# A change to a kernel

A Trainium2 kernel in raw Bass. Each change is traced through the code before it is run; then its result is given, and at the end why.

## The inputs

From the reference program:

~~~python
D_MODEL = 2048
BATCH = 1
SEQ = 512
DEPTH = 1
DEC_BATCH = 8
DEC_SEQ = 8
PAST_LEN = 2048
PAGE_SIZE = 128
ATT_WIDTH = D_MODEL // 2
SSM_WIDTH = D_MODEL - ATT_WIDTH
HEAD_DIM = 128
N_ATT_HEADS = ATT_WIDTH // HEAD_DIM
SSM_GROUP = 16
N_SSM_GROUPS = SSM_WIDTH // SSM_GROUP
SSM_STATE = 64
D_FF = 4 * D_MODEL
Q_BLOCK = 128
ALPHA = (2 * DEPTH) ** 0.25
BETA = (8 * DEPTH) ** -0.25
LN_EPS = 1e-5
N_MOD = 6
IN_COLS = 3 * ATT_WIDTH + N_ATT_HEADS + SSM_WIDTH
SCALE = HEAD_DIM ** -0.5
FORGET_BIAS_LO = 2.0
FORGET_BIAS_HI = 10.0
kernel_name = "fox_s5_parallel_heads_deepnorm_adaln_step"
~~~

The reference program's inputs, by name, type and shape:

~~~text
x_prompt: float32 [1, 512, 2048]
x_sample: float32 [8, 8, 2048]
c_prompt: float32 [1, 2048]
c_sample: float32 [8, 2048]
cache_k: float32 [1, 160, 128, 8, 128]
cache_v: float32 [1, 160, 128, 8, 128]
cache_logf: float32 [1, 160, 128, 8]
state_ssm_re: float32 [1, 8, 64, 64]
state_ssm_im: float32 [1, 8, 64, 64]
page_table: int32 [8, 16]
w_ada: float32 [1, 2048, 12288]
b_ada: float32 [1, 12288]
w_in: float32 [1, 2048, 4104]
b_f: float32 [1, 8]
w_o: float32 [1, 2048, 2048]
a_re: float32 [1, 64, 64]
a_im: float32 [1, 64, 64]
log_dt: float32 [1, 64]
b_re: float32 [1, 64, 64, 16]
b_im: float32 [1, 64, 64, 16]
c_re: float32 [1, 64, 16, 64]
c_im: float32 [1, 64, 16, 64]
d_skip: float32 [1, 64, 16]
w_glu: float32 [1, 64, 16, 32]
b_glu: float32 [1, 64, 32]
ln1_g: float32 [1, 2048]
ln1_b: float32 [1, 2048]
w_up: float32 [1, 2048, 8192]
w_down: float32 [1, 8192, 2048]
ln2_g: float32 [1, 2048]
ln2_b: float32 [1, 2048]
~~~

## The kernel

This version passes the check below. Parts that the changes do not touch are left out, as marked.

~~~python
import math
from contextlib import ExitStack
import concourse.bass as bass
from concourse import mybir
ALU = mybir.AluOpType
ACT = mybir.ActivationFunctionType
AX = mybir.AxisListType
F32 = mybir.dt.float32
F32R = mybir.dt.float32r
I32 = mybir.dt.int32
P = 128
D = 2048
KC = D // P
SEQ = 512
NB = 8
NQ = 8
NS = NB * NQ
NT = SEQ // P
TILES = NT + 1
# ... lines 20 to 25 left out
G = 64
GC = 16
NST = 64
T = 8
NCH = SEQ // T
NJ = NCH + NB
GP = G // 2
# ... lines 33 to 47 left out
GK = 2
CW = 512
# ... lines 50 to 61 left out
def program(nc, a, o):
    with ExitStack() as ctx:
        base = 16512
        end = 229368
        def at(name, shape, off, dt=F32):
            n = 4
            for s in shape[1:]:
                n *= s
# ... lines 70 to 77 stand in the diff
                  "s_done": ("p_s", 32), "n_acc": ("p_acc", 8), "n_ev": ("p_n", 32), "mx": ("lf_w", 1),
                  "d_const": ("hsel", 1), "totl": ("lf_e", 1), "offs": ("f_acc", 1), "D": ("lg", 1),
                  "D_out": ("v_out", 64), "exp": ("p_T", 32), "pt_t": ("p_t", 32), "pt_ev": ("kout", 8),
                  "o_n": ("kturn", 8), "o_T": ("tokT", 3), "o_ev": ("lfT", 1), "z2": ("lfo", 1),
# ... lines 82 to 91 stand in the diff
            return REUSED[name][1] if name in REUSED else 0
        def S(name):
            if name in REUSED:
                name = REUSED[name][0]
            if name not in sems:
                sems[name] = ctx.enter_context(nc.semaphore(name))
            return sems[name]
# ... lines 99 to 106 left out
        W0 = 20224
# ... lines 108 to 138 left out
        R0 = X0 + 73728
# ... lines 140 to 191 left out
        def split_act(e, g, gl, first, hid):
# ... lines 193 to 195 left out
            nc.scalar.activation(whi[gl % NW][:, :, :], rawt(g)[:, :, :], ACT.Copy).then_inc(S("w_hi"), 1)
        def split_dve(e, g, gl):
            e.wait_ge(S("w_hi"), g + 1)
            nc.vector.tensor_tensor(wlo[gl % NW][:, :, :], rawt(g)[:, :, :],
                                    whi[gl % NW][:, :, :].bitcast(F32), ALU.subtract).then_inc(S("w_lo"), 1)
# ... lines 201 to 204 left out
        def pe_chunk(e, c, g0, gl0, kinds, nk, hi, lo, sm, free, after=None, need=None, close=True, end=None,
                     tiles=range(TILES), where=bank):
# ... lines 207 to 237 left out
        def norm_dve(e, own, name, src, t, wait, rnd=0, dst=None, st=None):
# ... lines 239 to 261 left out
        def norm2_act(e, t, rnd):
            r = tile_rows(t)
            v = (rstd[0:r, 0:1], soft[0:r, 6:7])[rnd - 1]
            e.wait_ge(S("a_var"), TILES + 2 * t + rnd)
# ... lines 266 to 269 left out
        def turn_pe(e, name, src, t, rnd=0, only=None):
            e.wait_ge(S(name + "_xn"), TILES * rnd + t + 1)
# ... lines 272 to 286 left out
        def turn_keep(e, t):
            for i, (tt, q) in enumerate(GROUPS):
# ... lines 289 to 296 left out
                nc.scalar.activation(dst, src, ACT.Copy).then_inc(S("a_val"), 1)
        def modulate(e, own, j):
# ... lines 299 to 309 left out
            sh = modT[:, ks, 1:1 + NB].unsqueeze(3).to_broadcast(shape)
            own(nc.vector.tensor_tensor(v, v, sc, ALU.mult))
            nc.vector.tensor_tensor(v, v, sh, ALU.add).then_inc(S("m_val"), 1)
            for k in (4 * j + 1, 4 * j + 3):
                e.wait_ge(S("m_hi"), k + j + 1)
                nc.vector.tensor_tensor(xlo[:, k, :], xv[:, k, :], xhi[:, k, :].bitcast(F32),
                                        ALU.subtract).then_inc(S("m_low"), 1)
            e.wait_ge(S("m_hi"), 5 * j + 5)
            nc.vector.tensor_tensor(xsm[:, ks, NS:2 * NS], xsv[:, ks, :], xsm[:, ks, 0:NS].bitcast(F32),
                                    ALU.subtract).then_inc(S("m_low"), 1)
        def modulate_high(e, j):
            for k in range(4 * j, 4 * j + 4):
                e.wait_ge(S("m_val"), k + j + 1)
                nc.scalar.activation(xhi[:, k, :], xv[:, k, :], ACT.Copy).then_inc(S("m_hi"), 1)
            e.wait_ge(S("m_val"), 5 * j + 5)
            ks = slice(4 * j, 4 * j + 4)
            nc.scalar.activation(xsm[:, ks, 0:NS], xsv[:, ks, :], ACT.Copy).then_inc(S("m_hi"), 1)
        def modulate_low(e, k):
            e.wait_ge(S("m_hi"), k + k // 4 + 1)
            nc.gpsimd.tensor_tensor(xlo[:, k, :], xv[:, k, :], xhi[:, k, :].bitcast(F32),
                                    ALU.subtract).then_inc(S("m_lo"), 1)
        def turn_rows(e, own, name, shift):
            for i, (t, q) in enumerate(GROUPS):
# ... lines 333 to 340 left out
                sh = modT[:, shift * KC + 8 * q:shift * KC + 8 * q + 8, 1:1 + NB]
# ... lines 342 to 364 left out
        def turn_act(e, name, i):
            e.wait_ge(S(name + "_val"), NGR + i + 1)
            nc.scalar.activation(turn_dst(i, 0), turn_src(i), ACT.Copy).then_inc(S(name + "_hi"), 1)
        def turn_pool(e, name, i):
            e.wait_ge(S(name + "_hi"), i + 1)
            nc.gpsimd.tensor_tensor(turn_dst(i, 1), turn_src(i), turn_dst(i, 0).bitcast(F32),
                                    ALU.subtract).then_inc(S(name + "_lo"), 1)
# ... lines 372 to 376 left out
        ADB0 = [16 * len(range(3 + i, ADA1 * KC // GK, 6)) for i in range(3)]
# ... lines 378 to 444 left out
        def ada_slot(e, x):
# ... lines 446 to 450 left out
            for q in (2 * ph, 2 * ph + 1) if x < NGP else ():
                g = (n - ADA1) * NGC + q
                e.wait_ge(S(f"adb_full{g % 3}"), ADB0[g % 3] + 16 * (g // 3) + 16)
# ... lines 454 to 475 left out
        def p_sp(e):
            e.wait_ge(S("w_used"), NGT)
            e.wait_ge(S("fcum"), 1)
            for r in (0, 32):
                e.dma_start(nraw[r:r + H, :], nfc[:, 0:SEQ]).then_inc(S("bf_in"), 16)
# ... lines 481 to 511 left out
        def p_pool(e):
# ... lines 513 to 517 left out
            for k in range(8):
                e.dma_start(u_d[k * P:k * P + P, :, NCH:NJ], usb[:, k, :, :]).then_inc(S("usb_out"), 16)
# ... lines 520 to 523 left out
            for t in range(NT):
                e.wait_ge(S("kout"), 2 * t + 2)
                e.dma_start(o["k_prompt"][0, 0, t * P:t * P + P].rearrange("s h d -> s (h d)"),
                            kout[t][:, :]).then_inc(S(f"k_out{t % 2}"), 16)
# ... lines 528 to 533 left out
            sh = [P, GP, GC]
# ... lines 535 to 544 left out
            e.wait_ge(S("cc"), 2)
            for i in range(2):
                done = ("Y_re", "Y_im")[i]
                for k in range(2):
                    gs = slice(GH * k, GH * k + GH)
                    sh = [P, GH, T, GC]
# ... lines 551 to 556 left out
                    nc.gpsimd.tensor_tensor(y, y, ytmp[:, :, :, :], (ALU.add, ALU.subtract)[i]).then_inc(S(done), 1)
                    e.wait_ge(S(done), k + 1)
        def p_pe(e):
# ... lines 560 to 596 left out
            def values(h):
                e.wait_ge(S("p_T"), 4 * h + 4)
                if h >= 1:
                    e.wait_ge(S("cc"), 2)
# ... lines 601 to 635 left out
            for h in range(H):
# ... lines 637 to 639 left out
                if h == 1:
                    e.wait_ge(S("c_raw"), 256)
# ... lines 642 to 647 left out
        def p_dve(e):
# ... lines 649 to 656 left out
            e.wait_ge(S("bf_in"), 48)
# ... lines 658 to 660 left out
            nc.vector.tensor_tensor(nhl[lo, :], nraw[lo, :], nhl[lo, :].bitcast(F32), ALU.subtract).then_inc(
# ... lines 662 to 705 left out
        def p_act(e):
            def keys(n):
                t, hh = n // 2, n % 2
                e.wait_ge(S("kturn"), n + 1)
                nc.scalar.activation(kout[t][:, hh * 512:hh * 512 + 512], ps[6 + n % 2][:, :], ACT.Copy).then_inc(
# ... lines 711 to 728 left out
            def turned(h, tiles):
                for i in tiles:
                    n = 4 * h + i
                    e.wait_ge(S("p_t"), n + 1)
                    nc.scalar.activation(pT[h % 2][:, 0:i + 1, i * P:i * P + P],
                                         ps[4 + i % 2][:, 0:(i + 1) * P].rearrange("p (k n) -> p k n", n=P),
                                         ACT.Copy).then_inc(S("p_T"), 1)
            exps(0, range(NT))
            shares(0)
            for h in range(H):
# ... lines 739 to 749 left out
                if h == 1:
                    for i in range(2):
# ... lines 752 to 754 left out
                        nc.scalar.activation(cc[:, i], cT, ACT.Copy, scale=(1.0, -1.0)[i]).then_inc(S("cc"), 1)
                if h == H - 1:
                    e.wait_ge(S("powers"), 1)
                    nc.scalar.activation(ps[3][:, :], PR[:, :, :, :].rearrange("p i g t -> p (i g t)"), ACT.Copy).then_inc(
                        S("prp"), 1)
                e.wait_ge(S("p_acc"), h + 1)
                nc.scalar.activation(qT[:, h, :], ps[6 + h % 2][:, :], ACT.Copy).then_inc(S("p_o"), 1)
        kpad_d = scratch("kpad_d", (G, GC, 15 * GC))
        zs_d = scratch("zs_d", (AW, T, NJ))
        GH = GP // 2
        NX = GP // 2
        Y = [at(f"Y{i}", [P, GP, T + 1, GC], W0 + 18432 * i) for i in range(2)]
# ... lines 767 to 773 stand in the diff
        Hd = at("Hd", [P, 2, GP, NJ], W0 + 92160)
        craw = at("craw", [P, 2, 4, P], W0 + 36864)
        Kst = at("Kst", [32, GP, T * GC], W0 + 92160)
        Kbd = at("Kbd", [P, 2, GP, 32], W0 + 75776)
        zt = at("zt", [P, 8, 112], W0 + 83968)
        U = at("U", [P, G, NJ], W0 + 55296)
# ... lines 780 to 783 left out
        wbd = at("wbd", [P, 8, 2, P], W0 + 110592)
        zg = at("zg", [P, 8, T * NJ], W0 + 55296)
        Hst = at("Hst", [P, NCH + 1, 2, GP], R0 + 16384)
        bb = at("bb", [P, 2, GP, GC], W0 + 111104)
        bt = at("bt", [P, 2, GP, GC], W0 + 40960)
        cc = at("cc", [P, 2, GP, GC], W0 + 115200)
        Mb = [at(f"Mb{i}", [P, 8, P], R0 + 33280 + 4096 * i) for i in range(3)]
        P9 = at("P9", [P, T + 1, 2, GP], R0 + 49664)
        PR = at("PR", [P, 2, GP, T], R0 + 56064)
        hs = at("hs", [P, 2, NB, GP], R0 + 47616)
        prm = at("prm", [P, 16, GP], R0 + 51968)
        rt = at("rt", [P, 2, 2, GP], R0 + 54016)
        prmr = at("prmr", [GP, 2, P], R0 + 54528)
        h0 = at("h0", [P, 2, NB, GP], R0 + 45568)
        bgi = at("bgi", [8, 2, 8, GC], R0 + 58112)
        bgT = at("bgT", [P, 2, 8], R0 + 59392)
        d32 = at("d32", [32, GP], R0 + 59776)
        d32i = at("d32i", [GP, 32], R0 + 59904)
        ldi = at("ldi", [1, G], R0 + 60032)
# ... lines 803 to 808 stand in the diff
        XP = 8
        GLN = T * NJ // 2
# ... lines 811 to 817 stand in the diff
        GR = GK0 + 14
        assert GR + 4 == NGC * (ADA - ADA1)
        def adw_buf(g):
            return adw[g % 3] if g < GR else adx[g - GR]
# ... lines 822 to 825 left out
        K_TURN = {3: ADA2 + 1, 7: ADA2 + 2}
        K_MOD = {4: ADA2 + 1}
        def adw_load(e, g):
# ... lines 829 to 835 stand in the diff
                e.wait_ge(S("ada_g"), p - 1)
            if g < GR:
                e.wait_ge(S(f"adb_full{g % 3}"), ADB0[g % 3] + 16 * (g // 3) + 16)
            for k2 in range(GK):
                k = q * GK + k2
# ... lines 841 to 853 left out
        def adw_part(e, p):
            e.wait_ge(S("ada_used"), NGC * (p + 1))
            nc.scalar.activation(gparw[p % 2][:, :], ps[4 + p % 2][:, :], ACT.Copy).then_inc(S("ada_g"), 1)
# ... lines 857 to 872 left out
        def s_sp(e):
            p_done(e)
            for g in range(GW, GW + 3):
                adw_load(e, g)
            for i, n in enumerate(["state_ssm_re", "state_ssm_im"]):
                for k in range(2):
                    e.dma_start(h0r[:, i, k, :], a[n][0, 4 * k:4 * k + 4].rearrange(
                        "b (gp r) n -> (b gp) (r n)", r=2)).then_inc(S("prm_in"), 16)
            for g in range(GW + 3, GW + 8):
                adw_load(e, g)
# ... lines 883 to 897 stand in the diff
                for t in range(T):
                    e.dma_start(zs_d[256 * q:256 * q + 256].rearrange("(g e) t j -> t e g j", e=GC)[t],
                                Z[t * GC:t * GC + GC, 16 * q:16 * q + 16, :]).then_inc(S("z_out"), 16)
            def z_load(q):
                e.wait_ge(S("z_out"), 128 * q + 128)
                e.wait_ge(S("y_acc"), 4 * q + 4)
                e.dma_start(zg[:, 2 * q:2 * q + 2, :], zs_d[256 * q:256 * q + 256].rearrange(
                    "(k f) t j -> f k (t j)", f=P)).then_inc(S("zg_in"), 16)
            for b in range(8):
# ... lines 907 to 910 left out
                for s in range(T):
                    w = (T - 1 - s) * GC
                    e.dma_start(Mb[b % 3][s * GC:s * GC + GC, :, :],
# ... lines 914 to 920 stand in the diff
                                        a["w_glu"][0][:, :, i * GC:(i + 1) * GC].rearrange(
                                            "(k r) c e -> r c k e", r=8)[r]).then_inc(S("wbd"), 16)
                if b == 4:
# ... lines 924 to 929 left out
            for i, n in enumerate(["ssm_re", "ssm_im"]):
# ... lines 931 to 933 left out
                e.dma_start(o[n + "_prompt"][0, 0].rearrange("(gp r) n -> gp (r n)", r=2),
                            hout[0:GP, i, 2, :]).then_inc(S("st_out"), 16)
# ... lines 936 to 943 left out
            e.wait_ge(S("zg_in"), 64)
            e.wait_ge(S("st_out"), 96)
        def s_pe(e):
            p_done(e)
            def turn(b):
                e.wait_ge(S("X_re"), b + 1)
                e.wait_ge(S("X_im"), b + 1)
# ... lines 951 to 957 left out
            def inputs(b):
# ... lines 959 to 970 left out
                mm.then_inc(S("s_acc"), 1)
# ... lines 972 to 985 left out
            e.wait_ge(S("Kbd"), 1)
            e.wait_ge(S("s_prm"), 1)
            e.wait_ge(S("Y_re"), 2)
            e.wait_ge(S("Y_im"), 2)
            for b in range(8):
                if b >= 2:
                    e.wait_ge(S("K_ev"), b - 1)
                for q in range(4):
                    gp = 4 * b + q
                    acc = ps[6 + b % 2]
                    nc.tensor.matmul(acc[0:32, q * P:q * P + P], Kbd[:, 0, gp, :], Y[0][:, gp, 0:T, :], start=True,
                                     stop=False)
                    nc.tensor.matmul(acc[0:32, q * P:q * P + GC], dd[:, gp, :], eye16[:, :], start=False, stop=False,
                                     skip_group_check=True)
                    mm = nc.tensor.matmul(acc[0:32, q * P:q * P + P], Kbd[:, 1, gp, :], Y[1][:, gp, 0:T, :],
                                          start=False, stop=True)
                mm.then_inc(S("K_acc"), 1)
                if b < 7:
                    adw_pe(e, GK0 + 2 * b)
# ... lines 1005 to 1012 stand in the diff
            e.wait_ge(S("ada_g"), ADA - 1)
            e.wait_ge(S("ada_m"), ADA - 1)
            def states():
                e.wait_ge(S("hs"), 1)
                for i in range(2):
                    for k in range(2):
                        nc.tensor.transpose(ps[0][:, (2 * i + k) * P:(2 * i + k + 1) * P],
# ... lines 1020 to 1026 stand in the diff
                if b >= 2:
                    e.wait_ge(S("gelu"), 2 * b - 2)
                for q in range(4):
                    gp = 4 * b + q
                    acc = [ps[2 + 2 * (b % 2) + r][:, q * NJ:q * NJ + NJ] for r in range(2)]
# ... lines 1032 to 1034 left out
                    for i in range(2):
                        for r in range(2):
                            rp = slice(r * 64, r * 64 + 64)
                            mm = nc.tensor.matmul(acc[r], Y[i][rp, gp, 1:T + 1, :], Hd[rp, i, gp, :], start=False,
# ... lines 1039 to 1041 left out
            def gates(q):
                e.wait_ge(S("zg_in"), 16 * q + 16)
                if q == 0:
                    e.wait_ge(S("ada_m"), ADA)
                    e.wait_ge(S("wbd"), 256)
# ... lines 1047 to 1068 left out
        def s_pool(e):
            own = owns["pool"]
            p_done(e)
            e.dma_start(pageid[:, :], a["page_table"].rearrange("b (k o) -> (b k) o", o=1)).then_inc(S("pageid"), 16)
            e.dma_start(pages[:, :], a["page_table"].rearrange("(o b) k -> o (b k)", o=1)).then_inc(S("pages_in"), 16)
            nc.gpsimd.memset(zt[:, :, :], 0.0).then_inc(S("zt"), 1)
# ... lines 1075 to 1086 stand in the diff
            e.wait_ge(S("D_out"), B("D_out") + 16)
            e.wait_ge(S("y_acc"), 16)
            bias(e, 0)
        def x_part(e, own, b):
            gs = slice(2 * b, 2 * b + 2)
            sh = [P, 2, T, GC]
            side = b < XP
            tab = ps[3][:, :].rearrange("p (i g t) -> p i g t", i=2, g=GP) if side else PR
            pr, pi = (tab[:, k, gs, :].unsqueeze(3).to_broadcast(sh) for k in (0, 1))
            mid = [ps[2][:, i * 256:i * 256 + 256].rearrange("p (q t c) -> p q t c", q=2, t=T) if side else
                   (xtmp, xtmp2)[i][:, :, :, :] for i in (0, 1)]
            br, bi = (bb[:, k, gs, :].unsqueeze(2).to_broadcast(sh) for k in (0, 1))
# ... lines 1099 to 1101 left out
            if b:
                e.wait_ge(S("X_im"), b)
# ... lines 1104 to 1107 left out
            nc.vector.tensor_tensor(xr_, xr_, mid[0], ALU.subtract).then_inc(S("X_re"), 1)
            nc.vector.tensor_tensor(xi_, xi_, mid[1], ALU.add).then_inc(S("X_im"), 1)
# ... lines 1110 to 1127 left out
        V = nc.vector
# ... lines 1129 to 1178 left out
        def prm_powers(e, own):
            for k in range(2, T + 1):
                sh = [P, 2, GP]
# ... lines 1182 to 1188 left out
        def s_dve(e):
# ... lines 1190 to 1194 left out
            e.wait_ge(S("prp"), B("prp") + 1)
# ... lines 1196 to 1199 left out
            for b in range(2, NX):
                x_part(e, own, b)
            e.wait_ge(S("Kbd0"), 1)
            for r in range(2):
                ins = V.tensor_copy(Kbd[r * 64:r * 64 + 64, :, :, r * GC:r * GC + GC], bb[r * 64:r * 64 + 64])
            ins.then_inc(S("Kbd"), 1)
            e.wait_ge(S("Y_re"), 2)
            e.wait_ge(S("Y_im"), 2)
            e.wait_ge(S("eye16"), 1)
            dsh = [32, GP, 32]
            V.tensor_tensor(dd[:, :, :], ident[0:32, 0:32].unsqueeze(1).to_broadcast(dsh),
                            d32[:, :].unsqueeze(2).to_broadcast(dsh), ALU.mult).then_inc(S("s_prm"), 1)
            e.wait_ge(S("prm_T"), 2)
            nc.vector.tensor_copy(h0[:, :, :, :].rearrange("p i b g -> p (i b g)"), ps[2][:, :]).then_inc(
                S("prm_ev"), 1)
            e.wait_ge(S("prm_ev"), 2)
            e.wait_ge(S("S_ev"), NX)
            own(V.memset(Hst[:, 0, :, :], 0.0))
            sh = [P, 2, GP]
            l8r, l8i = (P9[:, T, i, :].unsqueeze(1).to_broadcast(sh) for i in (0, 1))
            V.tensor_tensor(rt[:, 0], P9[:, T], l8r, ALU.mult)
            own(V.tensor_tensor(rt[:, 1], P9[:, T], l8i, ALU.mult))
            V.tensor_tensor(L16[:, 0], rt[:, 0, 0], rt[:, 1, 1], ALU.subtract)
            own(V.tensor_tensor(L16[:, 1], rt[:, 0, 1], rt[:, 1, 0], ALU.add))
            HC = NCH // 2
            ev, od = (Sj[:, 0:NCH].rearrange("p (a b) i g -> p a b i g", b=2)[:, :, b] for b in (0, 1))
            full = [P, HC, GP]
            f8r, f8i = (P9[:, T, i, :].unsqueeze(1).to_broadcast(full) for i in (0, 1))
            tmp = Hst[:, 33:33 + HC]
            for i in (0, 1):
                ins = V.tensor_tensor(tmp[:, :, i], ev[:, :, i], f8r, ALU.mult)
            own(ins)
            own(V.tensor_tensor(od, od, tmp, ALU.add))
            for i in (0, 1):
                ins = V.tensor_tensor(tmp[:, :, i], ev[:, :, 1 - i], f8i, ALU.mult)
            own(ins)
# ... lines 1236 to 1260 stand in the diff
            own(V.tensor_tensor(hs[:, 0], hs[:, 0], Sj[:, NCH:NJ, 0, :], ALU.add))
            own(V.tensor_tensor(hs[:, 1], hs[:, 1], Sj[:, NCH:NJ, 1, :], ALU.add))
            hw = prm[:, 0:8, :]
            own(V.tensor_tensor(hw, h0[:, 1], l8i, ALU.mult))
            own(V.tensor_tensor(hs[:, 0], hs[:, 0], hw, ALU.subtract))
            own(V.tensor_tensor(hw, h0[:, 0], l8i, ALU.mult))
            V.tensor_tensor(hs[:, 1], hs[:, 1], hw, ALU.add).then_inc(S("hs"), 1)
            e.wait_ge(S("h_T"), 1)
            e.wait_ge(S("X_im"), NX)
            V.tensor_copy(hout[:, :, 0:2, :], ps[0][:, :].rearrange("p (i k n) -> p i k n", i=2, k=2)).then_inc(
                S("h_out"), 1)
            V.tensor_copy(hout[0:GP, :, 2, :], ps[1][0:GP, 0:2 * P].rearrange("p (i n) -> p i n", i=2)).then_inc(
# ... lines 1273 to 1280 left out
            V.tensor_tensor(pre[:, :, :], offs[:, :].unsqueeze(2).to_broadcast([P, H, PAGE]), pre[:, :, :],
                            ALU.subtract).then_inc(S("D"), 1)
# ... lines 1283 to 1290 left out
        def s_act(e):
            p_done(e)
            def state_inputs(b):
                if b == 0:
                    e.wait_ge(S("Y_re"), 2)
                    e.wait_ge(S("Y_im"), 2)
                e.wait_ge(S("s_acc"), b + 1)
                nc.scalar.activation(Sj[:, :, :, 2 * b:2 * b + 2].rearrange("p j i q -> p q i j"),
                                     ps[b % 2][:, 0:4 * NJ].rearrange("p (q i j) -> p q i j", q=2, i=2),
                                     ACT.Copy).then_inc(S("S_ev"), 1)
            for b in range(NX):
                e.wait_ge(S("X_t"), b + 1)
                if b >= 2:
                    e.wait_ge(S("s_acc"), b - 1)
                nc.scalar.activation(XT[b % 2][:, :, :], ps[6 + b % 2][:, :].rearrange("p (q n) -> p q n", q=4),
                                     ACT.Copy).then_inc(S("X_T"), 1)
# ... lines 1307 to 1312 left out
            state_inputs(NX - 1)
            for b in range(8):
                e.wait_ge(S("K_acc"), b + 1)
                nc.scalar.activation(Kst[:, 4 * b:4 * b + 4, :], ps[6 + b % 2][0:32, :].rearrange(
                    "p (q w) -> p q w", q=4), ACT.Copy).then_inc(S("K_ev"), 1)
                if b in K_PART:
                    adw_part(e, K_PART[b])
                if b in K_MOD:
                    adw_mod(e, K_MOD[b])
            adw_mod(e, ADA - 2)
            e.wait_ge(S("hst"), B("hst") + 1)
# ... lines 1324 to 1331 stand in the diff
                    e.wait_ge(S("h_out"), 3)
                for n in range(4 * q, 4 * q + 4):
                    k, half = n // 2, n % 2
# ... lines 1335 to 1338 left out
            for b in range(16):
                e.wait_ge(S("y_acc"), b + 1)
                zv = Z[:, 8 * (b // 2):8 * (b // 2) + 8, :].rearrange("p (q r) j -> p q r j", r=2)[:, :, b % 2, :]
                nc.scalar.activation(zv, ps[2 + b % 4][:, 0:4 * NJ].rearrange(
# ... lines 1343 to 1433 left out
        def bias(e, b):
# ... lines 1435 to 1448 left out
            nc.gpsimd.tensor_tensor(dhl[lo, :], draw[lo, :], dhl[lo, :].bitcast(F32), ALU.subtract).then_inc(
# ... lines 1450 to 1549 left out
        def kt_evac(e, i, odd):
            if i >= 2:
                e.wait_ge(S("s_done"), B("s_done") + i - 1)
            for h in range(odd, H, 2):
# ... lines 1554 to 1556 left out
                else:
                    nc.scalar.activation(KT[i % 2][:, h, :], ps[KTB[h % 4]][:, :], ACT.Copy).then_inc(S("kt_a"), 1)
        def d_act(e):
# ... lines 1560 to 1562 left out
            for i in range(NG):
# ... lines 1564 to 1569 left out
                nc.scalar.activation(sc[b % 2][:, i % KG * 512:i % KG * 512 + 512], ps[3 + i % 2][:, :],
                                     ACT.Copy).then_inc(S("s_cp"), 1)
# ... lines 1572 to 1671 left out
        feps = at("feps", [P, 1], FIN0 + 160)
# ... lines 1673 to 1728 left out
        def f_sp(e):
# ... lines 1730 to 1741 left out
            e.wait_ge(S("out"), 32 * TILES)
        def stream(e, split, chunks, evac, after=None):
# ... lines 1744 to 1756 left out
        def last_high(e, x):
            e.wait_ge(*raw_count(FG + x))
            e.wait_ge(S("w_used"), FUSED[x])
            nc.scalar.activation(FHI[x][:, :, :], raw[(FG + x) % NR][:, :, :], ACT.Copy).then_inc(S("w_hi"), 1)
        def last_low(e, x):
            e.wait_ge(S("w_hi"), FG + FS.index(x) + 1)
            nc.vector.tensor_tensor(FLO[x][:, :, :], raw[(FG + x) % NR][:, :, :], FHI[x][:, :, :].bitcast(F32),
                                    ALU.subtract).then_inc(S("w_lo"), 1)
# ... lines 1765 to 1768 left out
        def f_pool(e):
# ... lines 1770 to 1791 left out
            e.dma_start(brow[1][:, :], a["ln1_b"][:, D // 2:].to_broadcast([P, D // 2])).then_inc(S("gb_in"), 16)
            e.dma_start(grow[:, :], a["ln1_g"].to_broadcast([P, D])).then_inc(S("gb_in"), 16)
            e.dma_start(brow[0][:, :], a["ln1_b"][:, 0:D // 2].to_broadcast([P, D // 2])).then_inc(S("gb_in"), 16)
# ... lines 1795 to 1805 left out
            def gate_rows(n):
                cs = slice(n * CW, n * CW + CW)
                if n == 0:
                    e.wait_ge(S("x1_out"), 16 * TILES)
# ... lines 1810 to 1816 left out
            def last_rows():
# ... lines 1818 to 1822 left out
                e.dma_start(grow2[:, :], a["ln2_g"].to_broadcast([P, D])).then_inc(S("last_in"), 16)
                e.dma_start(brow2[:, :], a["ln2_b"].to_broadcast([P, D])).then_inc(S("last_in"), 16)
            for f in range(NF):
# ... lines 1826 to 1829 left out
                for i, t in enumerate(RT):
                    e.wait_ge(S("r_hi"), B("r_hi") + 4 * f + i + 1)
                    nc.gpsimd.tensor_tensor(rlo[f % 2][:, t, :], rv[f % 2][:, t, :],
                                            rhi[f % 2][:, t, :].bitcast(F32), ALU.subtract).then_inc(S("r_lo"), 1)
# ... lines 1834 to 1845 left out
        def mix_high(e, parts):
            for i in parts:
                dst, src = mix_part(i, 0)
                nc.scalar.activation(dst, src, ACT.Copy).then_inc(S("mix_hi"), 1)
        def mix_low(e, eng, parts, done):
            for i in parts:
                e.wait_ge(S("mix_hi"), B("mix_hi") + i + 1)
                dst, src = mix_part(i, 1)
                eng.tensor_tensor(dst, src, mix_part(i, 0)[0].bitcast(F32), ALU.subtract).then_inc(S(done), 1)
        def mix_ready(e):
            e.wait_ge(S("mix_lo_v"), B("mix_lo_v") + 6)
        def f_act(e):
# ... lines 1858 to 1861 left out
            def sample_low(ch):
                _, c, g0, ng, n = ch
                e.wait_ge(S("w_used"), g0 + ng)
                nc.scalar.activation(yt[0:NS, NT, n * CW:n * CW + CW], ps[bank_b(4, c)][64:128, :],
                                     ACT.Copy).then_inc(S("half"), 1)
# ... lines 1867 to 1904 left out
            def evac_f(ch):
                kind, c, g0, ng, x = ch
                e.wait_ge(S("w_used"), g0 + ng)
                if kind == "down":
                    e.wait_ge(S("csm_used"), 4 * x[0] + x[1])
                    nc.scalar.activation(csm[:, :], ps[bank(4, c)][64:128, :], ACT.Copy).then_inc(S("half"), 1)
# ... lines 1911 to 1918 left out
                def high(i):
                    e.wait_ge(S("r_sq"), B("r_sq") + 4 * f + i + 1)
                    nc.scalar.activation(rhi[f % 2][:, RT[i], :], rv[f % 2][:, RT[i], :],
                                         ACT.Copy).then_inc(S("r_hi"), 1)
                relu(RT[0])
                nc.scalar.activation(csu[:, :], ps[bank(4, c)][64:128, :], ACT.Copy).then_inc(S("half"), 1)
# ... lines 1925 to 1931 left out
            def split_f(g):
                if g in TURN_AT:
                    f = TURN_AT[g]
                    e.wait_ge(S("rs_T"), f + 1)
                    nc.scalar.activation(rsm[f % 2][:, :, 0:NS], ps[bank(0, up_chunk(f))][:, 0:4 * NS].rearrange(
                        "p (k n) -> p k n", k=4), ACT.Copy).then_inc(S("rs_hi"), 1)
# ... lines 1938 to 2088 left out
        def f_dve(e):
# ... lines 2090 to 2103 left out
            def second_scale(t):
                r = tile_rows(t)
                e.wait_ge(S("a_std"), TILES + 2 * t + 2)
# ... lines 2107 to 2119 left out
            def ln2(t):
                r = tile_rows(t)
                y = yt[0:r, t, :]
                e.wait_ge(S("a_std"), TILES + 2 * t + 1)
# ... lines 2124 to 2129 left out
            def ln3(t):
# ... lines 2131 to 2135 left out
                if t:
                    e.wait_ge(S("a_xn"), TILES + t)
# ... lines 2138 to 2189 left out
            e.wait_ge(S("x1_out"), 16 * TILES)
# ... lines 2191 to 2244 left out
            def split_f(g):
                if g in TURN_AT:
                    f = TURN_AT[g]
                    e.wait_ge(S("rs_hi"), f + 1)
                    V.tensor_tensor(rsm[f % 2][:, :, NS:], ps[bank(0, up_chunk(f))][:, 0:4 * NS].rearrange(
                        "p (k n) -> p k n", k=4), rsm[f % 2][:, :, 0:NS].bitcast(F32), ALU.subtract).then_inc(
# ... lines 2251 to 2262 left out
            V.memset(feps[:, :], EPS).then_inc(S("feps"), 1)
# ... lines 2264 to 2295 left out
            def centre(i):
# ... lines 2297 to 2305 left out
                V.scalar_tensor_tensor(znorm[i % 2][0:r, :], yt[0:r, t, :], fmean[0:r, i % 2:i % 2 + 1],
                                       grow2[0:r, :], ALU.add, ALU.mult).then_inc(S("fin_z"), 1)
            def finish(i):
# ... lines 2309 to 2311 left out
                e.wait_ge(S("fin_z"), B("fin_z") + i + 1)
# ... lines 2313 to 2329 left out
        def _(e):
            e.dma_start(crow[0:1, :], a["c_prompt"]).then_inc(S("c_in"), 16)
            e.dma_start(crow[1:1 + NB, :], a["c_sample"]).then_inc(S("c_in"), 16)
            e.dma_start(badar[:, :], a["b_ada"].rearrange("o (k p) -> (o k) p", p=P)).then_inc(S("bada_in"), 16)
            e.dma_start(bf[:, :], a["b_f"].rearrange("o h -> h o")).then_inc(S("bf_in"), 16)
# ... lines 2335 to 2349 left out
            for x in range(len(PJ) * NGC):
                for g in (2 * x, 2 * x + 1) if x < NGP else ():
# ... lines 2352 to 2354 left out
                    e.dma_start(adr[g % 3][:, :, :], ada_src(n, q)).then_inc(S(f"adb_full{g % 3}"), 16)
# ... lines 2356 to 2364 left out
        def _(e):
# ... lines 2366 to 2402 left out
            nc.gpsimd.tensor_tensor(wfl[:, :, 0:H], wfr[:, :, :], wfh[:, :, 0:H].bitcast(F32),
                                    ALU.subtract).then_inc(S("wf"), 1)
# ... lines 2405 to 2408 left out
            for c, (kind, col, half) in enumerate(PJ):
# ... lines 2410 to 2414 left out
                if kind == "u":
                    for t in range(NT):
                        e.wait_ge(S(f"out{t}"), c + 1)
                        r0 = half * CW + t * P
                        e.dma_start(u_d[r0:r0 + P, :, 0:NCH], ust[:, t, :, :]).then_inc(S("ust_out"), 16)
# ... lines 2420 to 2450 left out
        def _(e):
            e.wait_ge(S("c_in"), 32)
# ... lines 2453 to 2455 left out
            for n in range(ADA1):
# ... lines 2457 to 2459 left out
                nc.scalar.activation(gpart[n % 2][:, :], ps[n % 2][:, :], ACT.Copy).then_inc(S("ada_g"), 1)
# ... lines 2461 to 2477 left out
            for g in range(NGT + LAG):
                if 6 <= g < NGP + 6 and (g - 6) % 4 == 0:
                    n = ADA1 + (g - 6) // 4
                    e.wait_ge(S("ada_used"), NGC * (n + 1))
                    nc.scalar.activation(gpart[n % 2][:, :], ps[5 + n % 2][:, :], ACT.Copy).then_inc(S("ada_g"), 1)
                if g >= NGC + LAG - 1 and (g - LAG + 1) % NGC == 0:
# ... lines 2484 to 2488 left out
                    nc.scalar.activation(csum[c % 2][:, :], ps[bank(4, c)][64:128, :], ACT.Copy).then_inc(S("half"), 1)
# ... lines 2490 to 2500 left out
        def _(e):
# ... lines 2502 to 2505 left out
            e.wait_ge(S("bada_in"), 16)
# ... lines 2507 to 2534 left out
            e.wait_ge(S("wf"), 1)
# ... lines 2536 to 2557 left out
        def _(e):
# ... lines 2559 to 2566 left out
            e.wait_ge(S("scT"), 1)
            def first_norm(t):
                norm_dve(e, own, "a", xrow[t % 2], t,
                         lambda: e.wait_ge(S(f"x_in{t % 2}"), 16 * (t // 2) + 16)).then_inc(S("a_xn"), 1)
# ... lines 2571 to 2584 stand in the diff
            split_dve(e, 0, 0)
            split_dve(e, 1, 1)
            e.wait_ge(S("f_acc"), 1)
            e.wait_ge(S("bf_in"), 16)
# ... lines 2589 to 2595 left out
            own(nc.vector.scalar_tensor_tensor(lf3[:, :], lf1[:, :], -1.0, fcum[:, :], ALU.add, ALU.subtract))
# ... lines 2597 to 2634 left out
    arrays, ins, outs = {}, {}, {}
# ... lines 2636 to 2638 left out
        ins[name] = nc.dram_tensor(f"in_{name}", x.shape, mybir.dt.from_np(x.dtype), kind="ExternalInput").ap()
# ... lines 2640 to 2644 left out
~~~

## The check

Each version is built for the chip and then run in the instruction-level simulator with its race detector on. The run must end, and the outputs must be finite and agree with the reference within bounds. A version can fail by a data race, a semaphore race, a deadlock, NaN or inf, wrong values, a read of memory that it has not written, or a refusal by the build. The simulator fills memory that was never written with NaN and refuses most reads of bytes that still belong to an earlier tile.

## Change 1, to the kernel above

~~~diff
--- before.py
+++ after.py
@@ -70,8 +70,8 @@
             assert base + off + n <= end, (name, base + off + n, end)
             return nc.alloc_sbuf_tensor_at(name, shape, dt, offset=base + off)
         REUSED = {"page0": ("ada_full0", 176), "page1": ("ada_full1", 176), "page2": ("ada_full2", 176),
-                  "page3": ("adb_full0", 864), "page4": ("c_raw", 256), "page5": ("c_in", 32),
-                  "page6": ("bada_in", 16), "page7": ("adb_full1", 848), "page8": ("bf_in", 48),
+                  "page3": ("adb_full0", 848), "page4": ("c_raw", 256), "page5": ("c_in", 32),
+                  "page6": ("bada_in", 16), "page7": ("adb_full1", 816), "page8": ("bf_in", 48),
                   "page9": ("U_in", 128), "page10": ("prm_in", 160), "page11": ("bt_in", 32),
                   "kt_a": ("ada_g", 24), "kt_v": ("ada_m", 24), "kturn_d": ("ada_t", 24),
                   "page_used": ("ada_used", 192), "s_cp": ("p_exp", 32), "s_mx": ("p_mx", 32),
@@ -82,10 +82,10 @@
                   "mix_hi": ("X_re", 16), "mix_lo": ("X_im", 16), "mix_lo_v": ("silu", 1), "x1": ("X_t", 16), "r_hi": ("X_T", 16),
                   "r_lo": ("s_acc", 16), "r_sq": ("S_ev", 16), "y_row": ("y_acc", 16), "y_out": ("gelu", 16),
                   "y_acc2": ("glu", 16), "qz0": ("gain", 1), "qz": ("powers", 1), "draw0": ("bb", 1),
-                  "raw_full3": ("k_out", 32), "raw_full4": ("zg_in", 64), "raw_full5": ("adb_full2", 832),
+                  "raw_full3": ("k_out", 32), "raw_full4": ("zg_in", 64), "raw_full5": ("adb_full2", 816),
                   "p_sum": ("scT", 1), "selj": ("lf_l", 1), "x1_in": ("wf_in", 16), "g2_in": ("gb_in", 48), "fin_q": ("sig", 16),
                   "fin_std": ("s_prm", 1), "fin_m": ("K_ev", 8), "fin_s": ("K_acc", 8), "fin_y": ("m_val", 20),
-                  "fin_z": ("h_T", 1), "feps": ("wf", 1), "prp": ("cc", 2), "hst": ("cc", 4), "scan_end": ("cc", 3)}
+                  "fin_z": ("h_T", 1), "feps": ("wf", 1), "prp": ("cc", 2), "hst": ("cc", 3), "scan_end": ("cc", 4)}
         sems = {}
         owns = {}
         def B(name):
@@ -767,7 +767,7 @@
         Sj = at("Sj", [P, NJ, 2, GP], W0 + 36864)
         ytmp = at("ytmp", [P, GH, T, GC], W0 + 36864)
         bbt = at("bbt", [P, GP, GC], W0 + 119296)
-        dd = at("dd", [32, GP, 32], W0 + 115200)
+        dd = at("dd", [32, GP, 32], W0 + 110592)
         expi = at("expi", [P, GP], R0 + 61056, I32)
         expw = at("expw", [P, 3, GP], R0 + 60672)
         Z = at("Z", [P, G, NJ], W0 + 36864)
@@ -803,6 +803,7 @@
         eye16 = at("eye16", [32, GC], R0 + 60288)
         dT = at("dT", [32, GC], R0 + 60352)
         L16 = at("L16", [P, 2, GP], R0 + 60416)
+        L32 = at("L32", [P, 2, GP], R0 + 60672)
         h0r = at("h0r", [P, 2, 2, P], R0 + 16384)
         hout = at("hout", [P, 2, 3, P], W0 + 118784)
         zr = at("zr", [P, 8, T, NJ], R0 + 16384)
@@ -811,7 +812,7 @@
         adw = [at(f"adw{i}", [P, GK, CW], R0 + 33280 + 4096 * i) for i in range(3)]
         gparw = [at(f"gparw{i}", [P, CW], pos[0] + 2048 * i) for i in range(2)]
         assert pos[0] + 4096 <= W0
-        adx = [at(f"adx{i}", [P, GK, CW], W0 + 73728 + 4096 * i) for i in range(4)]
+        adx = [at(f"adx{i}", [P, GK, CW], W0 + x) for i, x in enumerate((83968, 88064, 118784, 114688))]
         selj = at("selj", [P, 32], FIN0)
         GW = 2 * NGP
         GK0 = GW + NX - 2
@@ -829,7 +830,7 @@
             if GW + 3 <= g < GR:
                 e.wait_ge(S("ada_used"), ADA1 * NGC + g - 2)
             e.dma_start(adw_buf(g)[:, :, :], ada_src(ORD[ADA1 + g // NGC], g % NGC)).then_inc(
-                S(f"adb_full{g % 3}"), 16)
+                S(f"adb_full{g % 3}") if g < GR else S("adx_full"), 16)
         def adw_pe(e, g):
             p, q = ADA1 + g // NGC, g % NGC
             if q == 0 and p >= ADA2 + 2:
@@ -883,15 +884,20 @@
             e.wait_ge(S("zt"), 1)
             e.dma_start(kpad_d.rearrange("g c w -> (g c) w").rearrange("(p x) w -> p x w", p=P)[:, :, 0:112],
                         zt[:, :, :]).then_inc(S("k_out"), 16)
+            e.wait_ge(S("k_out"), 16)
             for g in range(GW + 8, GR):
                 adw_load(e, g)
-            e.wait_ge(S("k_out"), 16)
+                if g == GK0 + 5:
+                    e.wait_ge(S("s_acc"), NX)
+                    e.wait_ge(S("X_im"), NX)
+                    e.wait_ge(S("Y_re"), 2)
+                    e.wait_ge(S("Y_im"), 2)
+                if g >= GK0 + 5 and (g - GK0) % 2 == 1 and g < GK0 + 12:
+                    adw_load(e, GR + (g - GK0 - 5) // 2)
             e.wait_ge(S("K_ev"), 8)
             e.dma_start(kpad_d.rearrange("(gp r) c w -> (r c) gp w", r=2)[:, :, 112:240], Kst[:, :, :]).then_inc(
                 S("k_out"), 16)
             e.wait_ge(S("ada_used"), NGC * ADA - 4)
-            for g in range(GR, GR + 4):
-                adw_load(e, g)
             e.wait_ge(S("k_out"), 32)
             def z_store(q):
                 e.wait_ge(S("gelu"), 4 * q + 4)
@@ -914,7 +920,7 @@
                                 kpad_d[8 * b:8 * b + 8, :, w:w + P].rearrange("g c w -> c g w")).then_inc(
                         S(f"M_in{b % 3}"), 16)
                 if b == 2:
-                    e.wait_ge(S("wbd0"), 1)
+                    e.wait_ge(S("wbd0"), 2)
                     for r in range(8):
                         for i in range(2):
                             e.dma_start(wbd[r * GC:r * GC + GC, :, i, r * GC:r * GC + GC],
@@ -1005,8 +1011,7 @@
                     adw_pe(e, GK0 + 2 * b + 1)
                 if b in K_TURN:
                     adw_turn(e, K_TURN[b])
-            for g in range(GR + 1, GR + 4):
-                e.wait_ge(S(f"adb_full{g % 3}"), ADB0[g % 3] + 16 * (g // 3) + 16)
+            e.wait_ge(S("adx_full"), 64)
             e.wait_ge(S("scan_end"), B("scan_end") + 1)
             for g in range(GR, GR + 4):
                 adw_pe(e, g)
@@ -1020,7 +1025,7 @@
                                             hs[:, i, 4 * k:4 * k + 4, :].rearrange("p b g -> p (b g)"), ident[:, :])
                     mm = nc.tensor.transpose(ps[1][0:GP, i * P:i * P + P], Hst[:, NCH, i, :], ident[:, :])
                 mm.then_inc(S("h_T"), 1)
-            e.wait_ge(S("Hd"), 2)
+            e.wait_ge(S("Hd"), 4)
             e.wait_ge(S("S_ev"), NX)
             def outputs(b):
                 e.wait_ge(S(f"M_in{b % 3}"), 128 * (b // 3) + 128)
@@ -1075,12 +1080,13 @@
             nc.gpsimd.memset(Kbd[:, :, :, :], 0.0).then_inc(S("Kbd0"), 1)
             e.wait_ge(S("K_acc"), 8)
             e.wait_ge(S("s_acc"), NX)
-            nc.gpsimd.memset(wbd[:, :, :, :], 0.0).then_inc(S("wbd0"), 1)
+            nc.gpsimd.memset(wbd[:, 0:4, :, :], 0.0).then_inc(S("wbd0"), 1)
             e.wait_ge(S("pageid"), 16)
             e.indirect_dma_start(lfr[:, :, :].rearrange("p s h -> p (s h)"), None,
                                  a["cache_logf"][0].rearrange("n s h -> n (s h)"),
                                  bass.IndirectOffsetOnAxis(ap=pageid[:, 0:1], axis=0)).then_inc(S("lf_in"), 16)
             e.wait_ge(S("ada_used"), NGC * ADA)
+            nc.gpsimd.memset(wbd[:, 4:8, :, :], 0.0).then_inc(S("wbd0"), 1)
             nc.gpsimd.memset(one[:, :], 1.0).then_inc(S("one"), 1)
             e.wait_ge(S("D"), B("D") + 1)
             e.dma_start(d_d[:, :, :], pre[:, :, :]).then_inc(S("D_out"), 16)
@@ -1236,25 +1242,53 @@
             V.tensor_tensor(od[:, :, 0], od[:, :, 0], tmp[:, :, 0], ALU.subtract)
             own(V.tensor_tensor(od[:, :, 1], od[:, :, 1], tmp[:, :, 1], ALU.add))
             l16r, l16i = (L16[:, i].unsqueeze(1).to_broadcast(sh) for i in (0, 1))
-            for j in range(0, NCH, 2):
-                V.tensor_tensor(rt[:, 0], Hst[:, j], l16r, ALU.mult)
-                own(V.tensor_tensor(rt[:, 1], Hst[:, j], l16i, ALU.mult))
-                own(V.tensor_tensor(rt[:, 0], rt[:, 0], Sj[:, j + 1], ALU.add))
-                V.tensor_tensor(Hst[:, j + 2, 0], rt[:, 0, 0], rt[:, 1, 1], ALU.subtract)
-                own(V.tensor_tensor(Hst[:, j + 2, 1], rt[:, 0, 1], rt[:, 1, 0], ALU.add))
-            e.wait_ge(S("K_acc"), 8)
-            e.wait_ge(S("k_out"), 32)
-            e.wait_ge(S("s_acc"), NX)
-            V.tensor_copy(Hd[:, :, :, NCH:NJ], h0[:, :, :, :].rearrange("p i b g -> p i g b"))
+            V.tensor_tensor(rt[:, 0], L16[:, :], l16r, ALU.mult)
+            own(V.tensor_tensor(rt[:, 1], L16[:, :], l16i, ALU.mult))
+            V.tensor_tensor(L32[:, 0], rt[:, 0, 0], rt[:, 1, 1], ALU.subtract)
+            own(V.tensor_tensor(L32[:, 1], rt[:, 0, 1], rt[:, 1, 0], ALU.add))
+            HQ = NCH // 4
+            o1, o3 = (Sj[:, 0:NCH].rearrange("p (a b) i g -> p a b i g", b=4)[:, :, b] for b in (1, 3))
+            wide = [P, HQ, GP]
+            w16r, w16i = (L16[:, i].unsqueeze(1).to_broadcast(wide) for i in (0, 1))
+            tmp = Hst[:, 33:33 + HQ]
+            for i in (0, 1):
+                ins = V.tensor_tensor(tmp[:, :, i], o1[:, :, i], w16r, ALU.mult)
+            own(ins)
+            own(V.tensor_tensor(o3, o3, tmp, ALU.add))
+            for i in (0, 1):
+                ins = V.tensor_tensor(tmp[:, :, i], o1[:, :, 1 - i], w16i, ALU.mult)
+            own(ins)
+            V.tensor_tensor(o3[:, :, 0], o3[:, :, 0], tmp[:, :, 0], ALU.subtract)
+            own(V.tensor_tensor(o3[:, :, 1], o3[:, :, 1], tmp[:, :, 1], ALU.add))
+            l32r, l32i = (L32[:, i].unsqueeze(1).to_broadcast(sh) for i in (0, 1))
+            for j in range(0, NCH, 4):
+                V.tensor_tensor(rt[:, 0], Hst[:, j], l32r, ALU.mult)
+                own(V.tensor_tensor(rt[:, 1], Hst[:, j], l32i, ALU.mult))
+                own(V.tensor_tensor(rt[:, 0], rt[:, 0], Sj[:, j + 3], ALU.add))
+                V.tensor_tensor(Hst[:, j + 4, 0], rt[:, 0, 0], rt[:, 1, 1], ALU.subtract)
+                own(V.tensor_tensor(Hst[:, j + 4, 1], rt[:, 0, 1], rt[:, 1, 0], ALU.add))
+            h4, h2 = (Hst[:, 0:NCH].rearrange("p (a b) i g -> p a b i g", b=4)[:, :, b] for b in (0, 2))
+            V.tensor_tensor(h2[:, :, 0], h4[:, :, 0], w16r, ALU.mult)
+            V.tensor_tensor(o3[:, :, 0], h4[:, :, 1], w16i, ALU.mult)
+            V.tensor_tensor(h2[:, :, 1], h4[:, :, 1], w16r, ALU.mult)
+            own(V.tensor_tensor(o3[:, :, 1], h4[:, :, 0], w16i, ALU.mult))
+            own(V.tensor_tensor(h2, h2, o1, ALU.add))
+            own(V.tensor_tensor(h2[:, :, 1], h2[:, :, 1], o3[:, :, 1], ALU.add))
+            V.tensor_tensor(h2[:, :, 0], h2[:, :, 0], o3[:, :, 0], ALU.subtract).then_inc(S("hst"), 1)
+            e.wait_ge(S("hst"), B("hst") + 1)
             he, ho = (Hst[:, 0:NCH].rearrange("p (a b) i g -> p a b i g", b=2)[:, :, b] for b in (0, 1))
             V.tensor_tensor(ho[:, :, 0], he[:, :, 0], f8r, ALU.mult)
             V.tensor_tensor(od[:, :, 0], he[:, :, 1], f8i, ALU.mult)
             V.tensor_tensor(ho[:, :, 1], he[:, :, 1], f8r, ALU.mult).then_inc(S("scan_end"), 1)
             own(V.tensor_tensor(od[:, :, 1], he[:, :, 0], f8i, ALU.mult))
             own(V.tensor_tensor(ho, ho, ev, ALU.add))
-            V.tensor_tensor(ho[:, :, 1], ho[:, :, 1], od[:, :, 1], ALU.add).then_inc(S("hst"), 1)
-            own(V.tensor_tensor(ho[:, :, 0], ho[:, :, 0], od[:, :, 0], ALU.subtract))
-            V.tensor_copy(Hd[:, 0, :, 0:NCH], Hst[:, 0:NCH, 0, :].rearrange("p j g -> p g j")).then_inc(S("Hd"), 1)
+            e.wait_ge(S("K_acc"), 8)
+            e.wait_ge(S("k_out"), 32)
+            e.wait_ge(S("s_acc"), NX)
+            V.tensor_copy(Hd[:, :, :, NCH:NJ], h0[:, :, :, :].rearrange("p i b g -> p i g b"))
+            hodd = Hd[:, :, :, 0:NCH].rearrange("p i g (a b) -> p i b a g", b=2)
+            V.tensor_tensor(hodd[:, 1, 1], ho[:, :, 1], od[:, :, 1], ALU.add).then_inc(S("Hd"), 1)
+            V.tensor_tensor(hodd[:, 0, 1], ho[:, :, 0], od[:, :, 0], ALU.subtract).then_inc(S("Hd"), 1)
             l8r, l8i = (P9[:, T, i, :].unsqueeze(1).to_broadcast([P, NB, GP]) for i in (0, 1))
             for i in range(2):
                 own(V.tensor_tensor(hs[:, i], h0[:, i], l8r, ALU.mult))
@@ -1324,8 +1358,10 @@
             e.wait_ge(S("K_acc"), 8)
             e.wait_ge(S("k_out"), 32)
             e.wait_ge(S("s_acc"), NX)
-            nc.scalar.activation(Hd[:, 1, :, 0:NCH], Hst[:, 0:NCH, 1, :].rearrange("p j g -> p g j"),
-                                 ACT.Copy).then_inc(S("Hd"), 1)
+            for i in range(2):
+                nc.scalar.activation(Hd[:, i, :, 0:NCH].rearrange("p g (a b) -> p g a b", b=2)[:, :, :, 0],
+                                     Hst[:, 0:NCH, i, :].rearrange("p (a b) g -> p g a b", b=2)[:, :, :, 0],
+                                     ACT.Copy).then_inc(S("Hd"), 1)
             adw_part(e, ADA - 1)
             def sigmoids(q):
                 if q == 0:
@@ -2571,14 +2607,14 @@
             first_norm(0)
             first_norm(1)
             for n in range(ADA1):
-                if 2 <= n + 1 < TILES:
-                    first_norm(n + 1)
                 e.wait_ge(S("ada_t"), n + 1)
                 m4 = modT[:, 4 * n:4 * n + 4, :]
                 own(nc.vector.tensor_reduce(
                     m4, ps[2 + n % 2][:, :].rearrange("p (b j i) -> p b i j", b=4, j=4)[:, :, 0:9, :], AX.X, ALU.add))
                 nc.vector.tensor_tensor(m4, m4, badaT[:, 4 * n:4 * n + 4].unsqueeze(2).to_broadcast([P, 4, 9]),
                                         ALU.add).then_inc(S("ada_m"), 1)
+                if 2 <= n + 1 < TILES:
+                    first_norm(n + 1)
                 if n >= 4:
                     e.wait_ge(S("ada_m"), n + 1)
                     modulate(e, own, n - 4)
~~~

### Trace

1. The diff, hunk by hunk.
 - REUSED: bases of `page3`, `page7` and `raw_full5` become 848, 816, 816. `hst` becomes ("cc", 3) and `scan_end` ("cc", 4).
 - `dd` moves to W0+110592. `L32` appears at R0+60672. The four `adx` tiles move to W0+83968, 88064, 118784 and 114688.
 - `adw_load` signals `adx_full` for g >= GR.
 - s_sp: the `k_out` 16 wait comes earlier, and the adx loads enter the loop behind four waits. The `wbd0` wait becomes 2.
 - s_pe: one `adx_full` 64 wait, and `Hd` 4.
 - s_pool: the `wbd` memset is split in two.
 - s_dve: the scan uses stride 4 with back-filling, and odd chunks go straight into `Hd`.
 - s_act: copies even chunks of both parts.
 - First block: `first_norm(n + 1)` moves behind the `ada_m` increment.

2. Constants. `page_used` has base 192 = NGC*ADA, with NGC = 16/2 = 8 and ADA = 24. The modulation groups give ADA1 = 8. The assert gives GR+4 = 128, so GR = 124 and GK0 = 110. With NX = 16, GW = 96. ADB0 = 16*(11, 10, 10) = 176, 160, 160.
 Old totals: 128 loads split 43/43/42 give 864/848/832, matching the old bases. New: 0..123 splits 42/41/41, giving 848, 816, 816. The three new bases are exact.

3. Do the cc waits stay unambiguous? cc reaches 2 in p_act, and 3 with `prp`. s_dve waits `B("prp") + 1` = 3. `hst` is now incremented first (4), DVE waits for 4, and the instruction carrying `scan_end` follows (5). ACT waits for 4 and PE for 5. Each value has a single producer.

4. Layout in bytes from W0. Kbd 75776..83968; zt 83968..87552; Hd 92160..110592; Kst 92160..108544; bb 111104..115200; cc 115200..119296; bbt 119296..121344; wbd 110592..118784; hout 118784..121856. dd is now 110592..114688 on partitions 0..31. adx0 and adx1 fill 83968..92160, adx3 114688..118784 and adx2 118784..122880. The lines around 780 and the size of the W region are left out.

5. Does dd overwrite live bb? Its readers are `x_part` and the two Kbd copies, all DVE and earlier in program order. The copy reading partitions 0..31 is r = 0; the r = 1 copy and waits on Y_re, Y_im and eye16 follow before dd is written. DVE is strict FIFO, and the Trainium skill's vector page warns of same-engine read-after-write; this is the reverse, a write after a read. No other engine is shown reading bb. cc is no longer touched by dd. PE reads dd only after `s_prm` 1.

6. adx loads, by hand. In the loop 104..123, g = 115 waits `ada_used` >= 64+113 = 177, then s_acc 16, X_im 16, Y_re 2, Y_im 2, and issues chunk 124 into adx0. g = 117, 119 and 121 issue 125, 126 and 127. `g < GK0 + 12` stops before 123.
 adx0 covers zt, whose DMA read is closed by `k_out` 16, now before the loop. adx2 covers cc's tail (closed by Y_re/Y_im) and bbt, a table temporary.
 adx3 covers bb's last 512 bytes, and the Kbd copy reads those. At g = 121, `ada_used` >= 183 requires chunk 118, which PE issues in K iteration b = 4, after `Kbd` 1. Closed.

7. Could SP block PE? Chunk 115 is loaded before the new waits. s_acc 16 is signalled before the K loop, and X and Y do not need SP's later work. For g = 123, 185 needs chunk 120 from b = 5. All four adx completions sum to 64, and PE waits for the full 64, so sharing one semaphore is sound. SP stores Kst after K_ev 8, from ACT without needing adx. There is no cycle.

8. wbd halves: 0:4 is 110592..114688, exactly dd's bytes; K_acc 8 closes PE's reads of dd and, through Kbd, DVE's reads of bb. 4:8 is 114688..118784, adx3's bytes; `ada_used` 192 closes its last matmul. SP waits `wbd0` 2 before loading wbd. Pool reaches the second memset through pageid and ada_used, neither of which depends on SP's b = 2. hout waits `h_T`, whose transposes follow adw_pe(127) in PE order.

9. L32 takes R0+60672..60928, inside expw (384 bytes). expw's users are in omitted parameter lines; its name and place suggest the exponential work before the powers. L16 ends exactly at 60672.

10. Scan arithmetic. rt0 = L16*r and rt1 = L16*i, so L32 = (rr-ii, ir+ri). Then o3 += L16*o1, with tmp0 = o1_i*i subtracted and tmp1 = o1_r*i added. At j = 0, Hst[4] = L32*Hst[0] + Sj[3]; j = 28 writes 32 from Sj[31]; j = 60 writes Hst[64] from Sj[63]. Hst has 65 rows. tmp is rows 33..48, its readers finished under `own` before the loop.
 Back-fill: h2 = L16*h4 + o1, so row 2 = L16*H0 + S'[1]. The scratch o3 is dead by then. The h2 imaginary result is under `own`, and the real one carries `hst`, waited next. Then od is scratch while ev, the even Sj rows, stays intact.

11. Hd: hodd[:, i, 1] has shape [P, 32, 32], as has ho[:, :, i]. ACT's [:, :, :, 0] views are [P, 32, 32] on both sides. DVE writes odd columns plus 64..71; ACT writes even ones. Increments are 2 + 2 = 4, the PE wait. Both engines wait K_acc, k_out and s_acc before covering Kst. ACT reads even Hst rows while DVE writes odd rows, which are disjoint. Odd Hst rows stay partial, but PE reads only row NCH = 64, behind `hs`. Operands are all fp32 SBUF.

12. Does the moved `first_norm` close a cycle? first_norm(2) now follows the wait `ada_t` 2, so PE and ACT must deliver turn 1 without tile 2's statistics. The deciding ACT lines 2457-2459 and the PE loop are left out. Three hidden lines before the gpart copy fit `ada_used` and a buffer-reuse wait, with norm work after it in 2461-2477, but this cannot be confirmed. Tiles 0 and 1 are still ahead of the loop, giving one tile of slack, and modulation starts at n = 4, after the last norm at n = 3.

13. Weighing. Counts, byte ranges and the algebra all close. What stays open is the hidden norm order (a possible deadlock), hidden tiles in 110592..111104 and expw's lifetime. The riskiest new access is the adx3 load over bb's tail, closed by `e.wait_ge(S("ada_used"), ADA1 * NGC + g - 2)` together with PE's `Kbd` wait. The forecast is a pass.

Verdict before the run: it passes the check (chance of passing: 77 in 100).

### Result

The version failed with a data race.

~~~text
RaceCondition: Single-core race (core 0)
WRITE(dd_130) without proper synchronization with prior op READ(bb_149) which is DVE instruction #551, but this WRITE is only synchronized with DVE instructions through #548.
Prior Instruction I-26851 : DVE TensorCopy wait:S[Kbd0]>=1 out=[dt.float32@Kbd_137_set:[[2048, 64], [32, 64], [1, 16]]] in=[dt.float32@bb_149_set:[[1024, 64], [1, 1024]]] 
Current Instruction I-26856 : DVE TensorTensor wait:S[eye16]>=1 out=[dt.float32@dd_130_set:[[1024, 32], [1, 1024]]] in=[dt.float32@ident_49_set:[[128, 32], [0, 32], [1, 32]], dt.float32@d32_164_set:[[32, 32], [1, 32], [0, 32]]] op=AluOpType.mult  update:S[s_prm]++1
~~~

## Why change 1 failed

Another version passed the same check. Against the failing version:

~~~diff
--- before.py
+++ after.py
@@ -1212,6 +1212,7 @@
             e.wait_ge(S("Y_re"), 2)
             e.wait_ge(S("Y_im"), 2)
             e.wait_ge(S("eye16"), 1)
+            e.wait_ge(S("Kbd"), 1)
             dsh = [32, GP, 32]
             V.tensor_tensor(dd[:, :, :], ident[0:32, 0:32].unsqueeze(1).to_broadcast(dsh),
                             d32[:, :].unsqueeze(2).to_broadcast(dsh), ALU.mult).then_inc(S("s_prm"), 1)
~~~

The fault is a write-after-read on the Vector queue, in bytes that the move created. `dd` now starts at W0+110592 and takes 4096 bytes per partition. `bb` takes 111104 to 115200. On partitions 0 to 31 they share 3584 bytes, 111104 to 114688.

I-26851, the r = 0 `V.tensor_copy(Kbd[...], bb[...])` over 64 partitions, reads them; I-26856 writes `dd` over them. The waits between are `Y_re`, `Y_im` and `eye16`. None reports that copy's completion, so the message finds the write synchronized only through #548, while the read is #551.

The rule comes from the message: for this checker, queue order alone does not order a Vector write after an earlier Vector read.

The repair's `e.wait_ge(S("Kbd"), 1)` waits for `ins.then_inc(S("Kbd"), 1)`, attached to the r = 1 copy. The passing run shows the checker takes this as covering the r = 0 copy too.

On a chip only the checker objects, by the Trainium skill's held-instruction model ("VectorE: DVE Perf Modes"). The r = 1 copy reads and writes from partition 64, quadrant 2; the `dd` instruction reads and writes from partition 0. A start-quadrant change holds it until every earlier Vector instruction has finished. The added wait makes explicit an order the model already gives. Not run on a chip.

The trace in hindsight. Step 5 went wrong. It asked the right question, "Does dd overwrite live bb?", and named the r = 0 copy, then closed on "DVE is strict FIFO" and "this is the reverse, a write after a read". It assumed that the checker accepts queue order for that case; no line or skill page says so.

The printed code gave a hint the other way. It wraps Vector results in `own(...)` and waits on its own semaphores, as in `e.wait_ge(S("hst"), B("hst") + 1)`. Step 5 listed the waits before `dd`, yet did not ask which one follows the `bb` reads: `Kbd` is incremented there and only PE is shown waiting on it. Step 13 repeated the error: it took the `bb` overlap as closed and ranked the adx3 load as the riskiest access.

At the old offset, 115200 to 119296, `dd` lay over `cc` and clear of `bb`; the `Y_re` and `Y_im` waits protected `cc`.

Step 12's open worry, the moved `first_norm(n + 1)`, stands in the passing version too and caused no deadlock there. The recounted bases, byte ranges, chunk numbers and `Hd` total hold.

To carry over. When a tile moves onto bytes that the same Vector queue read earlier, find, between the last such read and the new write, a semaphore wait that reports the read's completion or an explicit drain; in-order issue does not satisfy this checker.
